# A change to a kernel

A Trainium2 kernel in raw Bass. Each change is traced through the code before it is run; then its result is given, and at the end why.

## The inputs

From the reference program:

~~~python
D_MODEL = 1024
BATCH = 1
SEQ = 256
DEPTH = 1
D_MIX = D_MODEL
ATTN_WIDTH = D_MIX // 2
HGRN_WIDTH = D_MIX - ATTN_WIDTH
ATTN_HEAD_DIM = 64
N_Q_HEADS = ATTN_WIDTH // ATTN_HEAD_DIM
N_KV_HEADS = 2
KV_WIDTH = N_KV_HEADS * ATTN_HEAD_DIM
WINDOW = 128
ATTN_BLOCK = 128
HGRN_HEAD_DIM = 128
N_HGRN_HEADS = HGRN_WIDTH // HGRN_HEAD_DIM
HGRN_CHUNK = 64
N_EXPERTS = 32
TOP_K = 4
D_EXPERT = D_MODEL
SWIGLU_LIMIT = 7.0
SWIGLU_ALPHA = 1.702
LN_EPS = 1e-5
RMS_EPS = 1e-6
DEEPNORM_ALPHA = (2.0 * DEPTH) ** 0.25
DEEPNORM_BETA = (8.0 * DEPTH) ** -0.25
IN_WIDTHS = (ATTN_WIDTH, KV_WIDTH, KV_WIDTH, HGRN_WIDTH, HGRN_WIDTH, HGRN_WIDTH, HGRN_WIDTH, HGRN_WIDTH)
IN_COLS = sum(IN_WIDTHS)
IN_SPLITS = tuple(int(c) for c in np.cumsum(IN_WIDTHS)[:-1])
kernel_name = 'hymba_swa_hgrn2_moe_encoder'
_drawn_inputs = setup_inputs
def setup_inputs(seed: int = 0) -> dict:
    key = jax.random.key(seed)
    ks = jax.random.split(key, 20)
    f32 = jnp.float32
    nrm = lambda k, shape, sc: jax.random.normal(k, shape, f32) * sc
    col_scale = jnp.concatenate([
        jnp.full((w,), sc, f32) for w, sc in zip(
            IN_WIDTHS, (1.0, 1.0, DEEPNORM_BETA, 1.0, DEEPNORM_BETA, 1.0, 1.0, 1.0))])
    return {
        'x': nrm(ks[0], (BATCH, SEQ, D_MODEL), 1.0),
        'emb_ln_g': 1.0 + nrm(ks[1], (D_MODEL,), 0.02),
        'emb_ln_b': nrm(ks[2], (D_MODEL,), 0.02),
        'w_in': nrm(ks[3], (DEPTH, D_MODEL, IN_COLS), D_MODEL ** -0.5) * col_scale,
        'attn_sink': nrm(ks[4], (DEPTH, N_Q_HEADS), 0.5),
        'hgrn_lb_logits': nrm(ks[5], (2, DEPTH + 1, HGRN_WIDTH), 0.1),
        'hgrn_norm_g': 1.0 + nrm(ks[6], (DEPTH, HGRN_WIDTH), 0.02),
        'w_out': nrm(ks[7], (DEPTH, D_MIX, D_MODEL), D_MIX ** -0.5 * DEEPNORM_BETA),
        'ln1_g': 1.0 + nrm(ks[8], (DEPTH, D_MODEL), 0.02),
        'ln1_b': nrm(ks[9], (DEPTH, D_MODEL), 0.02),
        'w_router': nrm(ks[10], (DEPTH, D_MODEL, N_EXPERTS), D_MODEL ** -0.5),
        'b_router': nrm(ks[11], (DEPTH, N_EXPERTS), 0.01),
        'w_up': nrm(ks[12], (DEPTH, N_EXPERTS, D_MODEL, 2 * D_EXPERT), D_MODEL ** -0.5),
        'b_up': nrm(ks[13], (DEPTH, N_EXPERTS, 2 * D_EXPERT), 0.01),
        'w_down': nrm(ks[14], (DEPTH, N_EXPERTS, D_EXPERT, D_MODEL), D_EXPERT ** -0.5 * DEEPNORM_BETA),
        'b_down': nrm(ks[15], (DEPTH, N_EXPERTS, D_MODEL), 0.01),
        'ln2_g': 1.0 + nrm(ks[16], (DEPTH, D_MODEL), 0.02),
        'ln2_b': nrm(ks[17], (DEPTH, D_MODEL), 0.02),
    }
def setup_inputs(seed=0):
    import zlib
    import numpy as np
    out = dict(_drawn_inputs(seed))
    spreads = {}
    factors = {'attn_sink': 4.59,
     'hgrn_norm_g': 4.64,
     'b_router': 2.935,
     'b_up': 8.0,
     'b_down': 8.0,
     'ln2_g': 2.864,
     'ln2_b': 2.874}
    for name, (base, spread) in spreads.items():
        noise = np.random.default_rng([zlib.crc32(name.encode()), seed]).standard_normal(out[name].shape)
        drawn = base * np.exp(spread * noise) if base else spread * noise
        out[name] = __import__('jax').numpy.asarray(drawn.astype(out[name].dtype))
    for name, factor in factors.items():
        out[name] = (out[name] * factor).astype(out[name].dtype)
    return out
~~~

## The kernel

This version passes the check below. Parts that the changes do not touch are left out, as marked.

~~~python
from contextlib import ExitStack
import concourse.bass as bass
from concourse import mybir
F32 = mybir.dt.float32
BF16 = mybir.dt.bfloat16
I32 = mybir.dt.int32
U32 = mybir.dt.uint32
ALU = mybir.AluOpType
ACT = mybir.ActivationFunctionType
AX_X = mybir.AxisListType.X
P = 128
TOPK = 4
WINDOW = 128
HG_CHUNK = 64
LIMIT, SIG_ALPHA = 7.0, 1.702
# ... lines 16 to 20 left out
def counted(eng, sem):
    state = {"n": 0}
    def tick(ins):
        state["n"] += 1
        ins.then_inc(sem, 1)
    def settle():
        eng.wait_ge(sem, state["n"])
# ... lines 28 to 31 left out
def encoder_layer(nc, x, emb_ln_g, emb_ln_b, w_in, attn_sink, hgrn_lb_logits, hgrn_norm_g, w_out,
                  ln1_g, ln1_b, w_router, b_router, w_up, b_up, w_down, b_down, ln2_g, ln2_b, out):
    D = x.shape[2]
    KT = D // P
    TT = x.shape[1] // P
    TOK = TT * P
    NE = w_router.shape[2]
    FF = w_down.shape[2]
# ... lines 40 to 42 left out
    HW = hgrn_norm_g.shape[1]
    NH = HW // P
    NC = TOK // HG_CHUNK
    NPASS = NE + TOK * TOPK // (SLOTS + 1) + 1
    NPASS += NPASS % 2
    UPC, DNC = KT // 2, KT // 4
    CHUNKS = UPC + DNC
    CW = 4 * FF
# ... lines 51 to 53 left out
    GI = {g[0]: n for n, g in enumerate(GROUPS)}
    UNITS = [(n, h) for n, _, w in GROUPS for h in range(w // 256)]
    UI = {u: i for i, u in enumerate(UNITS)}
    WBUF = 6
    with ExitStack() as ctx:
        def sb(name, shape, dt=F32):
            return ctx.enter_context(nc.sbuf_tensor(name, shape, dt))
        def sem(name):
            return ctx.enter_context(nc.semaphore(name))
        bank = [ctx.enter_context(nc.psum_tensor(f"bank{i}", [P, 512], F32)) for i in range(8)]
        ring = sb("ring", [P, CHUNKS, CW])
        halves = ring[:, :, :].rearrange("p c (a n) -> p (c a) n", a=2)
        wbuf = sb("wbuf", [P, WBUF // 2, 4096])
        hT = sb("hT", [P, KT, TOK])
        half = ring[:, :, :].rearrange("p c (a n) -> p (c a) n", a=4)
        def wide(i):
            return half[:, i, :]
# ... lines 71 to 80 left out
        ysb = wbuf[:, 0, 0:512]
        xT = wbuf[:, 0, 512:1024].rearrange("p (k s) -> p k s", k=KT)
        actT = wbuf[:, 0, 1024:1536]
        bup = wbuf[:, 0, 2048:3072]
        bup16 = bup.bitcast(BF16)
        braw = halves[0:3 * NE, 2, :]
        bsplit = halves[:, 3, 0:1024]
        bsplit16 = bsplit.bitcast(BF16)
        glu, lin, sig = (wbuf[:, 0, o:o + 512] for o in (1536, 3072, 3584))
        act_ = sig
        X = sb("X", [P, TT, D])
        route = hT[:, :, :].rearrange("p k n -> p (k n)")
        hot = route[:, 0:2 * TT * TOPK * NE].rearrange("p (m t j e) -> p m t j e", m=2, t=TT, j=TOPK)
        pick = route[:, 512:512 + TT * SLOTS].rearrange("p (t n) -> p t n", t=TT)
        gpick = route[:, 640:640 + TT * 2 * SLOTS].rearrange("p (t n) -> p t n", t=TT)
        keyp, gatep = (route[:, o:o + TT * NPASS].rearrange("p (t n) -> p t n", t=TT) for o in (1024, 1152))
        keyT = route[0:NE, 1280:1280 + TOK]
# ... lines 98 to 116 stand in the diff
        ones = sb("ones", [P, P])
        below = sb("below", [P, P])
        maskF = sb("maskF", [P, P])
        maskB = sb("maskB", [P, P])
        dist = sb("dist", [P, TT, TOK])
        iota_s = sb("iota_s", [P, 2, SLOTS])
        part = sb("part", [P, 1])
        epsc = sb("epsc", [P, 2])
        warm = sb("warm", [P, 1])
        normg = sb("normg", [P, HW])
        wr = sb("wr", [P, KT, NE])
        br = sb("br", [P, NE])
        sink = sb("sink", [P, HQ])
        rows = sb("rows", [32, P])
        embT = sb("embT", [P, 2, KT])
        lbt = sb("lbt", [P, 2, 2, NH])
        lb = sb("lb", [P, 2, NH])
        oml = sb("oml", [P, 2, NH])
        lbs = sb("lbs", [P, 2, NH])
        lbe = sb("lbe", [P, 2, 2, NH])
# ... lines 137 to 141 left out
        decay = sb("decay", [P, 2, NH * NC])
        ssq = sb("ssq", [P, TT, NH])
        rr = sb("rr", [P, TT, NH])
# ... lines 145 to 149 left out
        g4 = sb("g4", [P, TT, TOPK])
        gs = sb("gs", [P, TT])
        mask = sb("mask", [P, TT, NE])
        gate = sb("gate", [P, TT, NE])
        key = sb("key", [P, TT, NE])
        cnt = sb("cnt", [NE, 8])
        esel = sb("esel", [P, NPASS])
        base = sb("base", [NE, NPASS])
        plan = sb("plan", [1, NPASS + 2], I32)
        xg = dist[:, :, :].rearrange("p t n -> p (t n)")
        bsel = sb("bsel", [P, SLOTS], BF16)
        trio = sb("trio", [P, NE])
        putT = sb("putT", [P, TOK])
        names = ("x_in0 x_in1 emb_in rows_in ln1_in ln2_in par_in "
                 "wout_in bias_in braw_in bup_split bup_in zeroed consts h_ready lb_ps proj_done job_done logf_ready logf_in exps_in "
                 "k_ready var_ready std_ready zg_sig mx_ready prob_ready prob_shared rec_cat rms_std mix_half "
# ... lines 166 to 172 stand in the diff
        proj_read = [sem(f"proj_read{i}") for i in range(len(GROUPS))]
        job_read = [sem(f"job_read{i}") for i in range(4)]
        chunk_in = [sem(f"chunk_in{i}") for i in range(BUFS)]
        BATCH = [(t, g) for t in range(TT) for g in range(NG)]
        def two(kind, b):
            return [(kind, b, 0), (kind, b, 1)]
        def two_of(name):
            return [("proj", name, 0), ("proj", name, 1)]
        STEPS = [("hT", t, i) for t in range(TT) for i in range(2)]
        STEPS += two_of("qa") + [("proj", "kv", 0)] + two_of("zf0") + two("score", 0) + two("score", 1)
        STEPS += two_of("zf1") + two("pT", 0) + two("score", 2)
        STEPS += two_of("qh") + two("pT", 1) + two("score", 3)
        STEPS += [("proj", "ih", 0), ("pv", 0, 0), ("proj", "ih", 1)] + two("pT", 2) + two("kpT", 0)
        STEPS += [("proj", "zg", 0)] + two("kpT", 1) + two("aT", 0) + two("aT", 1) + two("pT", 3)
        STEPS += [("proj", "zg", 1), ("pv", 1, 0), ("kv", 0, 0), ("kv", 1, 0)]
        STEPS += [("kv", 0, 1), ("kv", 1, 1), ("mix", 1, (0, 0)), ("kv", 0, 2), ("kv", 1, 2), ("mix", 1, (0, 1))]
        STEPS += [("o", 0, 0), ("mix", 0, (0, 0)), ("mix", 0, (0, 1)), ("catT", 2, 0), ("o", 1, 0)]
        STEPS += [("mix", 0, (1, 0)), ("catT", 3, 0), ("mix", 0, (1, 1)), ("mix", 1, (1, 0)), ("mix", 1, (1, 1))]
        STEPS += two("x1T", 0) + [("logit", 0, 0)] + two("x1T", 1) + [("logit", 1, 0)]
        jobs = [x for x in STEPS if x[0] not in ("proj", "mix", "logit")]
        J = {j: n for n, j in enumerate(jobs)}
        def job_is_done(eng, j):
# ... lines 195 to 198 left out
            return bank[J[j] % 4]
        def read(ins, j):
            ins.then_inc(job_read[J[j] % 4], 1)
        def proj_bank(name, i):
            return bank[4 + 2 * (GI[name] % 2) + i]
        def kpt(d):
            return hg[d]["Dl"].rearrange("p (t n) -> p t n", t=TT)
        def a_of(d):
            return hg[d]["A"][:, 0:TT * NH * HG_CHUNK].rearrange("p (t h n) -> p t h n", t=TT, h=NH)
        def unit_is_done(eng, name, half=1):
            eng.wait_ge(s["proj_done"], UI[name, half if (name, 1) in UI else 0] + 1)
        def tiles_of(ap, c):
            return ap.rearrange("p (h c n) -> p c h n", h=2, c=2)[:, c]
        def pair(name, c):
            return proj_bank(name, c)[:, :].rearrange("p (h n) -> p h n", h=2)
        def chunk_of(d, i):
# ... lines 215 to 237 stand in the diff
                sp.dma_start(X[:, t, :], x_v[:, t, :]).then_inc(s[f"x_in{t}"], 16)
            for u, (name, h) in enumerate(UNITS):
                if u == WBUF:
                    for i in range(3):
                        sp.dma_start(braw[i * NE:(i + 1) * NE, :], b_up[0]).then_inc(s["braw_in"], 16)
                if u >= WBUF:
                    sp.wait_ge(s["proj_done"], u - WBUF + 1)
                if u == 2:
                    for i, v in enumerate((emb_ln_g, emb_ln_b)):
                        sp.dma_start(lnp[:, i, :], v.partition_broadcast(P)).then_inc(s["emb_in"], 16)
                c0 = GROUPS[GI[name]][1] + 256 * h
                sp.dma_start(w_raw(u).rearrange("p (k n) -> p k n", k=KT),
                             w_in_v[:, :, c0:c0 + 256]).then_inc(win_in[u % WBUF], 16)
            sp.wait_ge(s["proj_done"], 8)
            sp.wait_ge(s["bup_split"], 7)
            sp.dma_start(bup, bsplit).then_inc(s["bup_in"], 16)
            sp.wait_ge(s["proj_done"], len(UNITS) - 3)
            for g in range(NG):
                sp.dma_start(wbuf[g * DH:(g + 1) * DH, 1, :].rearrange("p (k n) -> p k n", k=QPG),
                             w_out[0][g * QPG * DH:(g + 1) * QPG * DH, :].rearrange("(k p) n -> p k n", p=DH)).then_inc(s["wout_in"], 16)
            sp.wait_ge(s["proj_done"], len(UNITS) - 1)
            sp.dma_start(wbuf[:, 2, :].rearrange("p (k n) -> p k n", k=4), w_out_v[:, 4:8, :]).then_inc(s["wout_in"], 16)
            for t in range(TT):
                job_is_read(sp, ("pv", t, 0))
            sp.dma_start(lnp[:, 0, :], ln1_g[0].partition_broadcast(P)).then_inc(s["ln1_in"], 16)
            sp.dma_start(lnp[:, 1, :], ln1_b[0].partition_broadcast(P)).then_inc(s["ln1_in"], 16)
            for n in (0, 2, 3):
                load_chunk(sp, n)
            sp.wait_ge(s["mix_half"], TT)
            load_chunk(sp, 6)
            sp.wait_ge(s["job_done"], J["o", 1, 0] + 1)
# ... lines 269 to 287 stand in the diff
                e = sp.value_load(plan[0:1, bass.ds(p, 1)], min_val=0, max_val=NE - 1)
                for c in range(CHUNKS):
                    sp.wait_ge(s["chunk_used"], p * CHUNKS + c + 1 - CHUNKS)
                    load_chunk(sp, FIXED * CHUNKS + c, e)
            for i, v in enumerate((ln2_g, ln2_b)):
                sp.dma_start(lnp[:, i, :], v[0].partition_broadcast(P)).then_inc(s["ln2_in"], 16)
            for t in range(TT):
                for n in range(2):
                    w = slice(n * D // 2, (n + 1) * D // 2)
                    sp.wait_ge(s["y_normed"], 2 * t + n + 1)
                    sp.dma_start(out_v[:, t, w], X[:, t, w]).then_inc(s["stored"], 16)
            sp.wait_ge(s["stored"], 16 * 2 * TT)
        @block.gpsimd
        def _(pool):
            link, _, _, _ = counted(pool, s["pool_step"])
# ... lines 303 to 306 left out
            link(g.memset(ident[:, :], 0.0))
            const(g.affine_select(out=ident[:, :], in_=ident[:, :], compare_op=ALU.not_equal, fill=1.0, base=0,
# ... lines 309 to 320 left out
            link(g.iota(dist[:, :, :], pattern=[[-P, TT], [1, TOK]], base=0, channel_multiplier=-1,
                        allow_small_or_imprecise_dtypes=True))
            link(g.affine_select(out=dist[:, :, :], in_=dist[:, :, :], compare_op=ALU.is_ge, fill=FAR,
                                 base=WINDOW, pattern=[[P, TT], [-1, TOK]], channel_multiplier=1))
            const(g.affine_select(out=dist[:, :, :], in_=dist[:, :, :], compare_op=ALU.is_ge, fill=-FAR,
                            base=WINDOW, pattern=[[-P, TT], [1, TOK]],
# ... lines 327 to 334 left out
            second, third = slice(NE, 2 * NE), slice(2 * NE, 3 * NE)
# ... lines 336 to 348 left out
        def _(act):
# ... lines 350 to 385 left out
            def sig_gate(d):
                name = f"zf{d}"
                unit_is_done(act, name)
                tick(a.activation(tiles_of(hg[d]["k"], 0), pair(name, 0), ACT.Sigmoid))
                a.activation(tiles_of(hg[d]["k"], 1), pair(name, 1), ACT.Sigmoid).then_inc(proj_read[GI[name]], 1)
# ... lines 391 to 400 left out
            def probs(b):
                act.wait_ge(s["mx_ready"], b + 1)
                for j in range(QPG):
                    sc = score[b % 2][:, j * TOK:(j + 1) * TOK]
# ... lines 405 to 427 left out
            tick(a.copy(tiles_of(q4, 0), pair("qa", 0)))
            a.copy(tiles_of(q4, 1), pair("qa", 1)).then_inc(proj_read[GI["qa"]], 1)
# ... lines 430 to 450 left out
            for t in range(TT):
                job_is_done(act, ("o", t, 0))
                for h in range(NH):
                    w = slice(h * P, (h + 1) * P)
                    ins = a.activation(scanm[:, t * HW + h * P:t * HW + (h + 1) * P], job_bank(("o", t, 0))[:, w], ACT.Square,
                                       accum_out=ssq[:, t, h:h + 1])
                    tick(ins)
                settle()
                a.activation(rr[:, t, :], ssq[:, t, :], ACT.Sqrt, bias=epsc[:, 1:2], scale=1.0 / P).then_inc(s["rms_std"], 1)
                if t == 0:
                    job_is_done(act, ("catT", 2, 0))
                    read(a.copy(hT[:, 4:8, 0:P], job_bank(("catT", 2, 0))[:, :].rearrange("p (k n) -> p k n", k=4)),
                         ("catT", 2, 0))
            ln_std(1, 0)
            turned("x1T", 0, 0)
            turned("x1T", 0, 1)
            ln_std(1, 1)
            turned("x1T", 1, 0)
            preload(ACT.Exp)
            act.wait_ge(s["top_ready"], 1)
# ... lines 471 to 479 stand in the diff
            def expert_pass(p, last=False):
                for n in range(2):
                    act.wait_ge(s["glu_ready"], 2 * p + n + 1)
                    w = slice(n * 256, n * 256 + 256)
                    a.activation(sig[:, w], glu[:, w], ACT.Sigmoid, scale=SIG_ALPHA).then_inc(s["sig_ready"], 1)
                if last:
# ... lines 486 to 497 stand in the diff
            act.wait_ge(s["bias_in"], 32)
            act.sem_inc(s["put_ready"], 1)
            act.sem_inc(s["y_ready"], 1)
            last_pass = act.value_load(plan[0:1, NPASS + 1:NPASS + 2], min_val=NE - 1, max_val=NPASS - 2)
            expert_pass(0)
            with act.Fori(1, last_pass) as p:
                expert_pass(p)
            expert_pass(last_pass, last=True)
            for t in range(TT):
                ln_std(2, t)
        @block.vector
        def _(dve):
            v = nc.vector
            link, tick, settle, vstate = counted(dve, s["dve_step"])
            def norm_stats(src, t):
                for h in range(2):
                    tick(v.bn_stats(st[:, t, h, :], src[:, t, h * 512:(h + 1) * 512]))
# ... lines 515 to 542 left out
            v.tensor_tensor(lbe[:, :, :, :], lbt[:, :, :, :],
                            lbs[:, :, :].unsqueeze(2).broadcast_to([P, 2, 2, NH]), ALU.subtract).then_inc(s["lbm_ready"], 1)
            dve.wait_ge(s["consts"], CONSTS)
            link(v.tensor_tensor(trio[:, :], ident[:, 0:NE], ident[:, NE:2 * NE], ALU.add))
            link(v.tensor_tensor(trio[:, :], trio[:, :], ident[:, 2 * NE:3 * NE], ALU.add))
# ... lines 548 to 560 left out
            for g in range(NG):
                for o in range(2):
                    tick(v.tensor_copy(kpad[o * DH:(o + 1) * DH, g, o, :], proj_bank("kv", 0)[g * DH:(g + 1) * DH, 0:TOK]))
            tick(v.tensor_copy(va[:, :, :], proj_bank("kv", 1)[:, 0:TOK].rearrange("p (t n) -> p t n", t=TT)))
            settle()
            dve.sem_inc(proj_read[GI["kv"]], 1)
            def cseq(ap):
                return ap.rearrange("p (c n) -> p c n", n=HG_CHUNK)
            def gates(d):
                dve.wait_ge(proj_read[GI[f"zf{d}"]], 1)
                B = hg[d]
                for h in range(NH):
                    w = slice(h * TOK, (h + 1) * TOK)
# ... lines 574 to 576 left out
            def rescaled(d):
                B = hg[d]
                dve.wait_ge(s["logf_in"], d + 1)
                way = slice(None, None, -1) if d else slice(None)
                link(v.tensor_tensor_scan(B["C"][:, way], scanm, B["C"][:, way], 0.0, ALU.mult, ALU.add))
                last, ref = (HG_CHUNK - 1, HG_CHUNK // 2) if d == 0 else (0, HG_CHUNK - 1 - HG_CHUNK // 2)
                C3 = cseq(B["C"])
                shape = [P, NH * NC, HG_CHUNK]
                v.tensor_tensor(cseq(B["A"]), C3, C3[:, :, ref:ref + 1].broadcast_to(shape),
                                ALU.subtract).then_inc(s["exps_in"], 1)
                v.tensor_tensor(cseq(B["Dl"]), C3[:, :, last:last + 1].broadcast_to(shape), C3,
                                ALU.subtract).then_inc(s["exps_in"], 1)
            def q_in():
                unit_is_done(dve, "qh")
                tick(v.tensor_copy(tiles_of(qhT, 0), pair("qh", 0)))
                tick(v.tensor_copy(tiles_of(qhT, 1), pair("qh", 1)))
                settle()
                dve.sem_inc(proj_read[GI["qh"]], 1)
            def scaled(d):
                B = hg[d]
                dve.wait_ge(s["k_ready"], 4 * d + 4)
                last = HG_CHUNK - 1 if d == 0 else 0
                tick(v.tensor_copy(decay[:, d, :], cseq(B["qe"])[:, :, last]))
# ... lines 600 to 605 left out
            def scores(b):
# ... lines 607 to 609 left out
                for h in range(2):
                    job_is_done(dve, ("score", b, h))
                    for q in range(2):
                        head = g * QPG + 2 * q + h
                        slope = 2.0 ** (-8.0 * (head + 1) / HQ)
                        ins = v.scalar_tensor_tensor(
                            out=score[b % 2][:, (2 * q + h) * TOK:(2 * q + h + 1) * TOK], in0=dist[:, t, :],
                            scalar=slope * DH ** 0.5, in1=job_bank(("score", b, h))[:, q * TOK:(q + 1) * TOK],
# ... lines 618 to 629 left out
            def shared(b):
# ... lines 631 to 634 left out
                v.tensor_tensor(sc, sc, rden[:, b % 2, :].unsqueeze(2).broadcast_to([P, QPG, TOK]),
                                ALU.mult).then_inc(s["prob_shared"], 1)
            def masked(d):
                for t in range(TT):
                    job_is_done(dve, ("aT", d, t))
                    read(v.copy_predicated(a_of(d)[:, t, :, :],
                                           (maskF, maskB)[d][:, 0:HG_CHUNK].bitcast(I32).unsqueeze(1).broadcast_to([P, NH, HG_CHUNK]),
                                           job_bank(("aT", d, t))[:, 0:NH * HG_CHUNK].rearrange("p (h n) -> p h n", h=NH)),
                         ("aT", d, t))
            def states(d, i):
# ... lines 645 to 648 left out
                else:
                    job_is_read(dve, ("kv", d, i - 1))
                    for h in range(NH):
                        w = slice(h * P, (h + 1) * P)
# ... lines 653 to 655 left out
                        if h < NH - 1:
# ... lines 657 to 686 left out
            dve.sem_inc(proj_read[GI["zg"]], 1)
# ... lines 688 to 690 left out
            for t in range(TT):
                dve.wait_ge(s["rms_std"], t + 1)
                link(v.reciprocal(rr[:, t, :], rr[:, t, :]))
                for h in range(NH):
# ... lines 695 to 699 left out
                dve.sem_inc(s["rec_cat"], 1)
                dve.sem_inc(job_read[J["o", t, 0] % 4], 1)
# ... lines 702 to 711 left out
            for t in range(TT):
                for n in range(2):
                    dve.wait_ge(s["mix_done"], 2 * t + n + 1)
                    w = slice(n * 512, n * 512 + 512)
# ... lines 716 to 721 left out
                for n in range(2):
                    w = slice(n * 512, n * 512 + 512)
# ... lines 724 to 734 left out
            dve.sem_inc(s["top_ready"], 1)
# ... lines 736 to 748 left out
            for t in range(TT):
                v.tensor_scalar(pick[:, t, :], iota_s[:, 0, :], key[:, t, 0:1], None, ALU.is_equal).then_inc(s["picked"], 1)
            v.tensor_copy(bsel[:, :], trio[:, 0:1].broadcast_to([P, SLOTS])).then_inc(s["picked"], 1)
# ... lines 752 to 761 left out
            for i in range(1, TOK // SLOTS):
# ... lines 763 to 766 left out
            tick(v.tensor_copy(keyT, bank[5][0:NE, 0:TOK]))
            for c in range(2):
                tick(v.tensor_copy(putT[c * SLOTS:c * SLOTS + NE, :], bank[5][0:NE, TOK:2 * TOK]))
# ... lines 770 to 780 left out
            dve.sem_inc(s["sel_ready"], 1)
            tick(v.tensor_scalar(ident_a[:, :], ident[:, :], DEEP_ALPHA, None, ALU.mult))
# ... lines 783 to 791 left out
            dve.sem_inc(s["plan_read"], 1)
            done = vstate["n"]
            def expert_pass(p, here, following, last=False):
                dve.wait_ge(s["put_ps"], p + 1)
                for t in range(TT):
                    v.tensor_scalar(gpick[:, t, :], iota_s[:, :, :].rearrange("p a n -> p (a n)"),
                                    keyp[:, t, here], gatep[:, t, here],
                                    ALU.is_equal, ALU.mult).then_inc(s["picked"], 1)
                dve.wait_ge(s["gath_done"], p + 1)
                dve.wait_ge(s["chunk_used"], p * CHUNKS + 1)
                for t in range(0 if last else TT):
                    v.tensor_scalar(pick[:, t, :], iota_s[:, 0, :], keyp[:, t, following], None,
                                    ALU.is_equal).then_inc(s["picked"], 1)
                if not last:
                    v.tensor_copy(bsel[:, :], esel[:, following].broadcast_to([P, SLOTS])).then_inc(s["picked"], 1)
                for n in range(2):
                    dve.wait_ge(s["chunk_used"], p * CHUNKS + UPC)
# ... lines 809 to 822 stand in the diff
            expert_pass(0, slice(0, 1), slice(1, 2))
            last_pass = dve.value_load(plan[0:1, NPASS + 1:NPASS + 2], min_val=NE - 1, max_val=NPASS - 2)
            with dve.Fori(1, last_pass) as p:
                expert_pass(p, bass.ds(p, 1), bass.ds(p + 1, 1))
            expert_pass(last_pass, bass.ds(last_pass, 1), None, last=True)
            _, t3, s3, _ = counted(dve, s["tail_step"])
            dve.wait_ge(s["ln2_in"], 32)
            for t in range(TT):
                for n in range(2):
                    dve.wait_ge(s["scat_done"], 2 * t + n + 1)
                    t3(v.bn_stats(st[:, t, n, :], bank[4 + 2 * t + n][:, :]))
                s3()
                v.bn_aggr(mv[:, t, :], st[:, t, :, :]).then_inc(s["var_ready"], 1)
            for t in range(TT):
                dve.wait_ge(s["var_ready"], 2 * TT + t + 1)
                for n in range(2):
                    w = slice(n * 512, n * 512 + 512)
# ... lines 840 to 844 left out
                for n in range(2):
                    w = slice(n * 512, n * 512 + 512)
# ... lines 847 to 849 left out
        def _(pe):
            mm = nc.tensor.matmul
            tr = nc.tensor.transpose
            pe.wait_ge(s["consts"], IDENT_CONSTS)
            def turn(b, src, tiles):
                for n, (t, k) in enumerate(tiles):
                    ins = tr(b[:, n * P:(n + 1) * P], src[:, t, k * P:(k + 1) * P], ident[:, :])
                return ins
            def keep_warm(b, n):
                for _ in range(n):
                    mm(b[:, 0:P], ident[:, :], ident[:, :], start=True, stop=True)
            WARM = {("hT", 0, 0): 14, ("x1T", 1, 0): 3, ("x1T", 1, 1): 4}
            def project(name, half):
                u, g = UI[name, half], GI[name]
                if half == 0 and g == 1:
                    pe.wait_ge(s["lbm_ready"], 1)
                if half == 0 and g >= 2:
# ... lines 867 to 875 left out
                tiles = [slice(i * P, (i + 1) * P) for i in range(2)]
                side_by = slice(half * 256, half * 256 + 256)
                if name in ("zf0", "zf1", "qh", "qa"):
                    ins = products([(proj_bank(name, c)[:, side_by], tiles[c], slice(0, TOK)) for c in range(2)])
                elif name == "kv":
                    products([(proj_bank(name, 0)[:, 0:TOK], tiles[0], slice(0, TOK))])
                    for t in range(TT):
                        ins = products([(proj_bank(name, 1)[:, tiles[t]], tiles[1], tiles[t])], columns=False)
                else:
                    ins = products([(proj_bank(name, t)[:, side_by], slice(0, 256), tiles[t]) for t in range(TT)],
                                   columns=False)
                ins.then_inc(s["proj_done"], 1)
            def mix_out(t, part_, n):
# ... lines 889 to 897 left out
                for k in range(4 * part_, 4 * part_ + 4):
                    ins = mm(bank[4 + 2 * t + n][:, :], (attT if part_ == 0 else hT)[:, k, t * P:(t + 1) * P],
                             wbuf[:, 1 + k // 4, (k % 4) * D + n * 512:(k % 4) * D + (n + 1) * 512],
# ... lines 901 to 903 left out
                elif n == 1:
                    ins.then_inc(s["mix_half"], 1)
            def chunk_rows(c):
                return slice(HG_CHUNK * (c % 2), HG_CHUNK * (c % 2) + HG_CHUNK)
            def recur(o, t):
                for d in range(2):
                    job_is_read(pe, ("aT", d, t))
                for h in range(NH):
                    w = slice(h * P, (h + 1) * P)
# ... lines 913 to 920 left out
                for h in range(NH):
                    w = slice(h * P, (h + 1) * P)
                    for n, (d, i) in enumerate(across):
                        c = chunk_of(d, i)
                        final = h == NH - 1 and all(chunk_of(*x) % 2 != c % 2 for x in across[n + 1:])
                        ins = mm(o[chunk_rows(c), w], hg[d]["qe"][:, h * TOK + c * HG_CHUNK:h * TOK + (c + 1) * HG_CHUNK],
                                 S(d, i - 1)[:, w], start=False, stop=final)
                return ins
            def scores_of(b):
                t, g = BATCH[b]
                for q in range(2):
                    for i in range(2):
                        r = slice(i * DH, (i + 1) * DH)
                        ins = mm(job_bank(("score", b, i))[:, q * TOK:(q + 1) * TOK], qaT[r, g * 2 + q, t * P:(t + 1) * P],
# ... lines 935 to 937 left out
            def chunk_states(i):
                for h in range(NH):
                    w = slice(h * P, (h + 1) * P)
                    for d in range(2):
# ... lines 942 to 944 left out
                        if h == NH - 1:
                            ins.then_inc(s["job_done"], 1)
            for step in STEPS:
# ... lines 948 to 975 left out
                if step == ("hT", 1, 0):
                    pe.wait_ge(s["rows_in"], 48)
                    tr(bank[7][:, 0:32], rows[:, :], ident[0:32, 0:32]).then_inc(s["lb_ps"], 1)
# ... lines 979 to 981 left out
                elif kind == "x1T":
                    pe.wait_ge(s["x1_ready"], 2 * d + i + 1)
                    ins = turn(b, X, [(d, 4 * i + k) for k in range(4)])
                elif kind == "catT":
                    pe.wait_ge(s["rec_cat"], d - 1)
                    ins = turn(b, rec, [(d - 2, k) for k in range(4)])
                elif kind == "score":
# ... lines 989 to 993 left out
                elif kind == "pT":
                    pe.wait_ge(s["prob_shared"], d + 1)
                    for q in range(2):
                        for kt in range(TT):
                            src = score[d % 2][:, (2 * i + q) * TOK + kt * P:(2 * i + q) * TOK + (kt + 1) * P]
                            ins = tr(b[:, q * TOK + kt * P:q * TOK + (kt + 1) * P], src, ident[:, :])
                elif kind == "pv":
# ... lines 1001 to 1008 left out
                elif kind == "kpT":
                    pe.wait_ge(s["kpT_ready"], d + 1)
                    for h in range(NH):
                        ins = tr(b[:, h * P:(h + 1) * P], hg[d]["kp"][:, h * TOK + i * P:h * TOK + (i + 1) * P], ident[:, :])
                elif kind == "aT":
                    pe.wait_ge(s["aT_ready"], 2 * d + 2)
                    for h in range(NH):
                        for c in (0, 1):
                            w = slice(h * TOK + (2 * i + c) * HG_CHUNK, h * TOK + (2 * i + c + 1) * HG_CHUNK)
                            ins = mm(b[chunk_rows(c), h * HG_CHUNK:(h + 1) * HG_CHUNK], hg[d]["krel"][:, w], hg[d]["qrel"][:, w],
                                     start=True, stop=True)
                elif kind == "kv":
# ... lines 1021 to 1025 left out
                elif kind == "o":
# ... lines 1027 to 1037 left out
            def places():
                pe.wait_ge(s["gate_ready"], 1)
                pe.wait_ge(s["ex_ready"], 1)
                for t in range(TT):
                    tr(bank[5][0:NE, t * P:(t + 1) * P], key[:, t, :], ident[:, :])
                    tr(bank[5][0:NE, TOK + t * P:TOK + (t + 1) * P], gate[:, t, :], ident[:, :])
                mm(bank[7][0:NE, 1:2], below[0:NE, 0:NE], cnt[:, 4:5], start=True, stop=True).then_inc(s["route_done"], 1)
            def passes():
                pe.wait_ge(s["sel_ready"], 1)
                for t in range(TT):
                    w = slice(t * P, (t + 1) * P)
                    o = slice(128 + t * NPASS, 128 + (t + 1) * NPASS)
                    mm(bank[6][:, o], keyT[:, w], esel[0:NE, :], start=True, stop=False)
                    mm(bank[6][:, o], ones[0:NE, :], base[:, :], start=False, stop=True)
                    mm(bank[6][:, 256 + t * NPASS:256 + (t + 1) * NPASS], putT[0:NE, w], esel[0:NE, :], start=True, stop=True)
                mm(bank[4][0:1, 0:NPASS], part[0:NE, 0:1], esel[0:NE, :], start=True, stop=True)
                mm(bank[4][0:1, NPASS:NPASS + 1], cnt[:, 4:5], ones[0:NE, 0:1], start=True, stop=True).then_inc(s["plan_ps"], 1)
            def gather():
                for t in range(TT):
                    for c in range(2):
                        ins = mm(bank[0][c * SLOTS:(c + 1) * SLOTS, :], pick[:, t, :], X[:, t, c * 512:(c + 1) * 512],
                                 start=(t == 0), stop=(t == TT - 1))
                ins.then_inc(s["gath_done"], 1)
# ... lines 1061 to 1067 stand in the diff
                    r = slice((q % 2) * SLOTS, (q % 2 + 1) * SLOTS)
                    ins = mm(bank[4 + q][:, :], putT[r, (q // 2) * P:(q // 2 + 1) * P], ysb[r, :], start=start, stop=last)
                    if last:
                        ins.then_inc(s["scat_done"], 1)
            def residual():
# ... lines 1073 to 1091 stand in the diff
                            ins = mm(bank[n][c * SLOTS:(c + 1) * SLOTS, :], xT[:, k, :],
                                     wk[:, o:o + 512], start=(k == 0), stop=(k == KT - 1))
                    if k % 2 == 1:
                        ins.then_inc(s["chunk_used"], 1)
                    if k == 0:
                        if isinstance(p, int) and p == 0:
                            places()
                            pe.wait_ge(s["bup_in"], 16)
                        for n in range(2):
                            for c in range(2):
                                mm(bank[n][c * SLOTS:(c + 1) * SLOTS, :], bsel[:, :],
                                   bup16[:, c * FF + n * 512:c * FF + (n + 1) * 512], start=False, stop=False)
                    if isinstance(p, int) and (p, k) == (0, 4):
                        passes()
                    if last and k == 3:
                        put_back(p)
            def put_back(p):
                if isinstance(p, int) and p == 0:
                    pe.wait_ge(s["plan_read"], 1)
                pe.wait_ge(s["y_ready"], p + 1)
                pe.wait_ge(s["put_ready"], p + 1)
                scatter(start=isinstance(p, int) and p == 0)
                if isinstance(p, int) and p == RESIDUAL:
                    residual()
            def expert_pass(p, last=False):
                hidden(p, last)
                if not last:
                    put_back(p)
                pe.wait_ge(s["picked"], NPICK * p + TT + 1 + TT)
                for t in range(TT):
                    ins = tr(bank[2][:, t * P:(t + 1) * P], gpick[:, t, :], ident[:, :])
# ... lines 1123 to 1150 stand in the diff
            keep_warm(bank[0], 4)
            pe.wait_ge(s["picked"], TT + 1)
            gather()
            pe.sem_inc(s["put_ps"], 1)
            keep_warm(bank[1], 3)
            gather_turned(0)
# ... lines 1157 to 1164 stand in the diff
                expert_pass(p)
            expert_pass(last_pass, last=True)
            pe.wait_ge(s["y_ready"], npass + 1)
            pe.wait_ge(s["put_ready"], npass + 1)
            scatter(last=True)
_INS = ['x', 'emb_ln_g', 'emb_ln_b', 'w_in', 'attn_sink', 'hgrn_lb_logits', 'hgrn_norm_g', 'w_out', 'ln1_g', 'ln1_b',
        'w_router', 'b_router', 'w_up', 'b_up', 'w_down', 'b_down', 'ln2_g', 'ln2_b']
_OUTS = [((1, 256, 1024), 'float32')]
def kernel(**inputs):
    import numpy as _np
    import concourse.bacc as _bacc
    from concourse import mybir as _mybir
    from concourse.bass_utils import run_bass_kernel_spmd as _run
    nc = _bacc.Bacc("TRN2", target_bir_lowering=False, num_devices=1)
    arrays, args = {}, []
    for name in _INS:
# ... lines 1181 to 1183 left out
    for i, (shape, dtype) in enumerate(_OUTS):
# ... lines 1185 to 1190 left out
~~~

## The check

Each version is built for the chip and then run in the instruction-level simulator with its race detector on. The run must end, and the outputs must be finite and agree with the reference within bounds. A version can fail by a data race, a semaphore race, a deadlock, NaN or inf, wrong values, a read of memory that it has not written, or a refusal by the build. The simulator fills memory that was never written with NaN and refuses most reads of bytes that still belong to an earlier tile.

## Change 1, to the kernel above

~~~diff
--- before.py
+++ after.py
@@ -98,19 +98,21 @@
         dlt = route[0:NE, 1536:1536 + 3 * NPASS].rearrange("p (i n) -> p i n", i=3)
         def w_raw(u):
             return wbuf[:, u % WBUF // 2, u % 2 * 2048:(u % 2 + 1) * 2048]
-        lncat = sb("lncat", [P, 2 * TT * D])
+        tail_mem = sb("tail_mem", [P, 4 * NH * TOK + 2 * TT * D])
+        lncat = tail_mem[:, 4 * NH * TOK:]
         lnp = lncat[:, 0:2 * D].rearrange("p (i n) -> p i n", i=2)
         kpad = lnp[:, 0, :].rearrange("p (g o n) -> p g o n", g=NG, o=2)
         attT = lncat[:, 2 * D:3 * D].rearrange("p (k n) -> p k n", n=TOK)
         rec = lncat[:, 3 * D:4 * D].rearrange("p (t n) -> p t n", t=TT)
-        mixa = sb("mixa", [P, 4 * NH * TOK])
+        mixa = tail_mem[:, 0:4 * NH * TOK]
         qhT = mixa[:, 0:1024]
         ih = mixa[:, 3072:4096].rearrange("p (t n) -> p t n", t=TT)
         gz = mixa[:, 2048:3072].rearrange("p (t n) -> p t n", t=TT)
         qaT = mixa[:, 1024:2048].rearrange("p (j n) -> p j n", j=HQ // 2)
-        side = [wbuf[:, 1, :], mixa[:, :], wbuf[:, 2, :], lncat[:, :]]
-        BUFS = CHUNKS + len(side)
+        BUFS = CHUNKS + 4
         FIXED = NE - 2
+        DOUBLE = 3 * CHUNKS
+        FINE = (UPC - 1, CHUNKS - 1)
         va = sb("va", [P, TT, P])
         ident = sb("ident", [P, P])
         ident_a = sb("ident_a", [P, P])
@@ -166,7 +168,7 @@
                  "mix_done hT_params x1_ready logit_done top_ready g4_ready mask_ready gate_ready "
                  "rank_done ex_ready route_done key_ready sel_ready plan_ps plan_ready lbm_ready lb_exp "
                  "kpT_ready aT_ready S_ready chunk_used picked put_ps gath_done xg_ready xT_ps actT_ps "
-                 "scat_done plan_read put_ready xT_ready actT_ready y_ready glu_ready sig_ready act_ready "
+                 "scat_done plan_read put_ready xT_ready actT_ready y_ready glu_ready lin_ready sig_ready act_ready "
                  "y_normed stored dve_step act_step pool_step tail_step").split()
         s = {n: sem(n) for n in names}
         win_in = [sem(f"win_in{i}") for i in range(WBUF)]
@@ -215,23 +217,39 @@
             return i if d == 0 else NC - 1 - i
         w_in_v = w_in[0].rearrange("(k p) n -> p k n", p=P)
         w_out_v = w_out[0].rearrange("(k p) n -> p k n", p=P)
-        up_v = w_up[0].rearrange("e (j p a) n -> e j p (a n)", p=P, a=2)
+        up_v = w_up[0].rearrange("e (j p a) n -> e j p (a n)", p=P, a=4)
         dn_v = w_down[0].rearrange("e (i p a) n -> e i p (a n)", p=P, a=4)
         x_v = x[0].rearrange("(t p) n -> p t n", p=P)
         out_v = out[0].rearrange("(t p) n -> p t n", p=P)
         block = ctx.enter_context(nc.Block())
-        def buffer(n):
+        ring8, wbuf8 = (m[:, :, :].rearrange("p c n -> p (c n)") for m in (ring, wbuf))
+        def buffer(n, units=1):
             b = n % BUFS
-            return ring[:, b, :] if b < CHUNKS else side[b - CHUNKS]
+            home, at = (ring8, b) if b < CHUNKS else (wbuf8, b - CHUNKS + 1) if b < CHUNKS + 2 else (tail_mem, b - CHUNKS - 2)
+            return home[:, at * CW:(at + units) * CW]
+        def joined(n):
+            return DOUBLE <= n < FIXED * CHUNKS and n % CHUNKS < UPC
+        def pieces(n):
+            if n >= FIXED * CHUNKS and n % CHUNKS in FINE:
+                return slice(0, CW // 2), slice(CW // 2, CW)
+            return (slice(0, CW),)
+        landed, seen = {}, [0] * BUFS
+        for n in range(FIXED * CHUNKS):
+            by = (n - n % 2 if joined(n) else n) % BUFS
+            seen[by] += not (joined(n) and n % 2)
+            landed[n] = (by, 16 * seen[by])
         def load_chunk(sp, n, e=None):
             c = n % CHUNKS
-            if e is None:
-                src = (up_v[n // CHUNKS, c] if c < UPC else dn_v[n // CHUNKS, c - UPC])
-            elif c < UPC:
-                src = up_v[bass.ds(e, 1), c].rearrange("a p n -> (a p) n")
+            if c >= UPC:
+                src = dn_v[n // CHUNKS, c - UPC] if e is None else dn_v[bass.ds(e, 1), c - UPC].rearrange("o p n -> (o p) n")
             else:
-                src = dn_v[bass.ds(e, 1), c - UPC].rearrange("o p n -> (o p) n")
-            sp.dma_start(buffer(n), src).then_inc(chunk_in[n % BUFS], 16)
+                w = slice(c % 2 * CW, (c % 2 + 1) * CW)
+                src = up_v[n // CHUNKS, c // 2, :, w] if e is None else \
+                    up_v[bass.ds(e, 1), c // 2, :, w].rearrange("o p n -> (o p) n")
+            for w in pieces(n):
+                sp.dma_start(buffer(n)[:, w], src[:, w]).then_inc(chunk_in[n % BUFS], 16)
+        def load_two(sp, n):
+            sp.dma_start(buffer(n, 2), up_v[n // CHUNKS, n % CHUNKS // 2]).then_inc(chunk_in[n % BUFS], 16)
         @block.sync
         def _(sp):
             for t in range(TT):
@@ -269,19 +287,24 @@
             for n in (4, 5):
                 load_chunk(sp, n)
             sp.wait_ge(s["rec_cat"], TT)
-            for n in (1, 7):
+            for n in (1, 8):
                 load_chunk(sp, n)
             sp.wait_ge(s["zeroed"], 1)
             for c in range(2):
                 sp.dma_start(ysb[c * SLOTS:c * SLOTS + NE, :], b_down[0][:, c * 512:(c + 1) * 512]).then_inc(s["bias_in"], 16)
             sp.wait_ge(s["mix_done"], 2 * TT)
-            load_chunk(sp, 8)
+            load_chunk(sp, 7)
             sp.wait_ge(s["job_done"], J["catT", 3, 0] + 1)
             sp.wait_ge(s["x1_ready"], 2 * TT)
             load_chunk(sp, 9)
             for n in range(BUFS, (FIXED + 1) * CHUNKS):
-                sp.wait_ge(s["chunk_used"], n - BUFS + 1)
-                load_chunk(sp, n)
+                if joined(n):
+                    if n % 2 == 0:
+                        sp.wait_ge(s["chunk_used"], n + 1 - BUFS + 1)
+                        load_two(sp, n)
+                else:
+                    sp.wait_ge(s["chunk_used"], n - BUFS + 1)
+                    load_chunk(sp, n)
             sp.wait_ge(s["plan_ready"], 3)
             npass = sp.value_load(plan[0:1, NPASS:NPASS + 1], min_val=NE, max_val=NPASS - 1)
             with sp.Fori(NE - 1, npass) as p:
@@ -471,9 +494,10 @@
             for t in range(TT):
                 a.activation(g4[:, t, :], m8[:, t, 0:TOPK], ACT.Exp, bias=nm0[:, t:t + 1],
                              accum_out=gs[:, t:t + 1]).then_inc(s["g4_ready"], 1)
-            def tokens_in(p):
+            def tokens_out(p):
                 act.wait_ge(s["gath_done"], p + 1)
                 a.copy(xg, bank[0][:, :]).then_inc(s["xg_ready"], 1)
+            def tokens_in(p):
                 act.wait_ge(s["xT_ps"], p + 1)
                 a.copy(xT.rearrange("p (c i) s -> p i c s", c=2),
                        bank[1][:, :].rearrange("p (i c s) -> p i c s", i=4, c=2)).then_inc(s["xT_ready"], 1)
@@ -486,12 +510,15 @@
                     preload(ACT.Sqrt)
                 act.wait_ge(s["put_ps"], p + 2)
                 a.copy(putT[:, :], bank[2][:, 0:TOK]).then_inc(s["put_ready"], 1)
+                if not last:
+                    tokens_out(p + 1)
                 act.wait_ge(s["actT_ps"], p + 1)
                 a.copy(actT, bank[3][:, :]).then_inc(s["actT_ready"], 1)
                 if not last:
                     tokens_in(p + 1)
                 act.wait_ge(s["chunk_used"], (p + 1) * CHUNKS)
                 a.copy(ysb, bank[2][:, :]).then_inc(s["y_ready"], 1)
+            tokens_out(0)
             tokens_in(0)
             preload(ACT.Sigmoid)
             act.wait_ge(s["plan_ready"], 3)
@@ -809,14 +836,14 @@
                     pair = bank[n][:, :].rearrange("p (f two) -> p f two", two=2)
                     w = slice(n * 256, n * 256 + 256)
                     v.tensor_scalar(glu[:, w], pair[:, :, 0], LIMIT, None, ALU.min).then_inc(s["glu_ready"], 1)
-                    v.tensor_scalar(lin[:, w], pair[:, :, 1], LIMIT, -LIMIT, ALU.min, ALU.max).then_inc(s["dve_step"], 1)
+                    v.tensor_scalar(lin[:, w], pair[:, :, 1], LIMIT, -LIMIT, ALU.min, ALU.max).then_inc(s["lin_ready"], 1)
                 for n in range(2):
                     w = slice(n * 256, n * 256 + 256)
-                    dve.wait_ge(s["dve_step"], done + 4 * p + 2 + n)
+                    dve.wait_ge(s["lin_ready"], 2 * p + n + 1)
                     dve.wait_ge(s["glu_ready"], 2 * p + n + 1)
                     v.scalar_tensor_tensor(out=lin[:, w], in0=lin[:, w], scalar=1.0, in1=glu[:, w],
                                            op0=ALU.add, op1=ALU.mult).then_inc(s["dve_step"], 1)
-                    dve.wait_ge(s["dve_step"], done + 4 * p + 3 + n)
+                    dve.wait_ge(s["dve_step"], done + 2 * p + n + 1)
                     dve.wait_ge(s["sig_ready"], 2 * p + n + 1)
                     v.tensor_tensor(act_[:, w], lin[:, w], sig[:, w], ALU.mult).then_inc(s["act_ready"], 1)
             dve.wait_ge(s["plan_ready"], 3)
@@ -1061,7 +1088,7 @@
             def gather_turned(p):
                 pe.wait_ge(s["xg_ready"], p + 1)
                 for i in range(4):
-                    ins = tr(bank[1][:, i * P:(i + 1) * P], xg[:, i // 2 * 256 + i % 2:(i // 2 + 1) * 256:2], ident[:, :])
+                    ins = tr(bank[1][:, i * P:(i + 1) * P], xg[:, i::4], ident[:, :])
                 ins.then_inc(s["xT_ps"], 1)
             def scatter(start=False, last=False):
                 for q in range(4):
@@ -1073,19 +1100,21 @@
                 for q in range(4):
                     mm(bank[4 + q][:, :], ident_a[:, :], X[:, q // 2, (q % 2) * 512:(q % 2 + 1) * 512], start=False, stop=False)
             NPICK, RESIDUAL = 2 * TT + 1, 1
-            def weights(p, c):
+            def weights(p, c, half=0):
                 if isinstance(p, int):
-                    n = p * CHUNKS + c
-                    pe.wait_ge(chunk_in[n % BUFS], 16 * (n // BUFS + 1))
-                else:
-                    n = FIXED * CHUNKS + c
-                    pe.wait_ge(chunk_in[n % BUFS], 16 * p + 16)
-                return buffer(n)
+                    if half == 0:
+                        by, count = landed[p * CHUNKS + c]
+                        pe.wait_ge(chunk_in[by], count)
+                    return buffer(p * CHUNKS + c)
+                if c in FINE:
+                    pe.wait_ge(chunk_in[c], 32 * p + 16 + 16 * half)
+                elif half == 0:
+                    pe.wait_ge(chunk_in[c], 16 * p + 16)
+                return buffer(FIXED * CHUNKS + c)
             def hidden(p, last):
                 pe.wait_ge(s["xT_ready"], p + 1)
                 for k in range(KT):
-                    if k % 2 == 0:
-                        wk = weights(p, k // 2)
+                    wk = weights(p, k // 2, k % 2)
                     for n in range(2):
                         for c in range(2):
                             o = k % 2 * 2 * FF + c * FF + n * 512
@@ -1123,28 +1152,31 @@
                 ins.then_inc(s["put_ps"], 1)
                 if last:
                     keep_warm(bank[3], 12)
+                if not last:
+                    pe.wait_ge(s["picked"], NPICK * p + 2 * TT + 2 + TT)
+                    pe.wait_ge(s["glu_ready"], 2 * p + 1)
+                    pe.wait_ge(s["lin_ready"], 2 * p + 1)
+                    gather()
                 pe.wait_ge(s["act_ready"], 2 * p + 2)
                 for i in range(4):
                     ins = tr(bank[3][:, i * P:(i + 1) * P], act_[:, i::4], ident[:, :])
                 ins.then_inc(s["actT_ps"], 1)
                 if not last:
-                    pe.wait_ge(s["picked"], NPICK * p + 2 * TT + 2 + TT)
-                    gather()
+                    gather_turned(p + 1)
                 else:
                     keep_warm(bank[0], 4)
                 pe.wait_ge(s["actT_ready"], p + 1)
                 pe.wait_ge(s["put_ready"], p + 2)
                 for i in range(DNC):
-                    wk = weights(p, UPC + i)
                     for a in range(4):
+                        if a % 2 == 0:
+                            wk = weights(p, UPC + i, a // 2)
                         at = a * P + i * SLOTS
                         for c in range(2):
                             ins = mm(bank[2][c * SLOTS:(c + 1) * SLOTS, :], actT[:, at:at + SLOTS],
                                      wk[:, a * D + c * 512:a * D + (c + 1) * 512],
                                      start=(i == 0 and a == 0), stop=(i == DNC - 1 and a == 3))
                     ins.then_inc(s["chunk_used"], 1)
-                    if i == 0 and not last:
-                        gather_turned(p + 1)
             for t in range(TT):
                 for hh in range(2):
                     job_is_read(pe, ("x1T", t, hh))
@@ -1157,8 +1189,8 @@
             keep_warm(bank[0], 3)
             for p in range(FIXED):
                 expert_pass(p)
-            for n in range(FIXED * CHUNKS, (FIXED + 1) * CHUNKS):
-                pe.sem_inc(chunk_in[n % BUFS], 16 * (FIXED - n // BUFS))
+            for c in range(CHUNKS):
+                pe.sem_inc(chunk_in[c], (32 if c in FINE else 16) * FIXED - 16 * seen[c])
             npass = pe.value_load(plan[0:1, NPASS:NPASS + 1], min_val=NE, max_val=NPASS - 1)
             last_pass = pe.value_load(plan[0:1, NPASS + 1:NPASS + 2], min_val=NE - 1, max_val=NPASS - 2)
             with pe.Fori(FIXED, last_pass) as p:
~~~

### Trace

1. Hunks in order.
 - `tail_mem` [P, 8192] now holds `mixa` (first 4096) and `lncat` (last 4096). `side` goes; `DOUBLE` = 18 and `FINE` = (3, 5) are new.
 - New semaphore `lin_ready`.
 - `up_v` gets a=4. `buffer` and `load_chunk` are rewritten; `joined`, `pieces`, `landed` and `load_two` are new.
 - SP: chunks 7 and 8 swap places; joined loads; pieces in passes from 30 on.
 - ACT: `tokens_out` is split off and comes before the `actT` copy.
 - DVE: `lin_ready` takes over from part of `dve_step`.
 - PE: stride-4 transposes into bank 1; new `weights`; `gather` and `gather_turned` move earlier; new `sem_inc` amounts.

2. Sizes. KT=8, TT=2, NE=32, UPC=4, DNC=2, CHUNKS=6, CW=4096, BUFS=10, FIXED=30; SLOTS is taken as 64 from the bank rows (its line is left out). `tail_mem` is the sum of the two old tensors, so SBUF does not grow.

3. Which memory is each buffer? b=0..5 are the ring; 6 and 7 are `wbuf8` units 1 and 2; 8 is `mixa`; 9 is `lncat`. Formerly 7 was `mixa` and 8 was `wbuf` unit 2. The diff loads 8 after `rec_cat` >= TT, where `mixa` was loaded before, and 7 after `mix_done` >= 4, which ends the reads of `w_out` in `wbuf[:, 2]`. The swap matches the new homes.

4. Does a joined load stay in one home? Joined pairs begin at even n with n%6 = 0 or 2, so b is 0, 2, 4, 6 or 8, and pairs 0-1, 2-3, 4-5 (ring), 6-7 (wbuf units 1, 2) and 8-9 (tail_mem) are contiguous. n=18: b=8, the whole of tail_mem, waiting `chunk_used` >= 18+1-10+1 = 10, so chunks 0..9 are consumed; tenants 8 and 9 are free. n=20: b=0, wait 12, tenants 10 and 11 free. n=176 is joined only if 176%6 = 2, true: b=6, wait 168. All safe. PE needs nothing later than chunk n-9 to reach that count, so no cycle arises.

5. Do rows of `w_up` still meet the right tokens? Chunk c takes j=c//2 and columns (c%2)*4096 on, so k = 2c + k%2 is row (k//4)*512 + 4p + k%4. `xg[:, i::4]` turned gives out[p, c*64+s] = x[s, c*512+4p+i]. The `xT` copy puts it at k = 4c+i. That equals row (k//4)*512 + 4p + k%4. The pairing is right.

6. Counts on `chunk_in` in the fixed passes. n=18 adds one to seen[8], and landed[19] = (8, same count). PE waits the even buffer's semaphore for both halves; every count is fed by one DMA, issued after the former tenant was consumed. `load_two` increments `chunk_in[n % BUFS]`, which is `by`. These agree.

7. Rebase before the loop: `sem_inc(chunk_in[c], (32 or 16)*30 - 16*seen[c])`. After it, with all fixed loads landed, the base is 480 or 960. PE has met every `landed` wait by then. Pass 30 then waits 496 for plain c; one DMA gives 16. Closed for plain c.

8. PE order in `expert_pass`. `gather` for p+1 overwrites bank 0, which DVE reads for n=0; it waits `glu_ready` and `lin_ready` >= 2p+1, both incremented by those reads. `picked` needs 5p+8: 3 at the start, 5 per pass, then 2+2+1. That agrees. `pick` is rewritten by DVE only after `gath_done`. Bank 1 is rewritten by `gather_turned(p+1)` after `act_ready` >= 2p+2, and DVE's second `lin` was finished for that product. No hole.

9. Cycle between ACT and PE? ACT: sig, putT copy, `tokens_out(p+1)` waiting `gath_done` >= p+2, then `actT`. PE: put transpose, gather, act transposes, `gather_turned` waiting `xg_ready` >= p+2, then `actT_ready`. PE's gather needs only DVE, whose picks wait on `gath_done` >= p+1. ACT's wait is therefore met, then PE's. `xg` was last read by transposes counted in `xT_ps` >= p+1, awaited earlier by ACT. No deadlock.

10. DVE counts. `dve_step` now gets one increment per n, so `done + 2*p + n + 1` is met exactly by the product just issued. `lin_ready` 2p+n+1 is fed by DVE alone, in order. Correct.

11. FINE pieces. For n >= 180 and c in (3, 5), `load_chunk` runs `for w in pieces(n): sp.dma_start(buffer(n)[:, w], src[:, w]).then_inc(chunk_in[n % BUFS], 16)`: two DMAs of [128, 2048], back to back, on one semaphore with no wait between. PE waits `32 * p + 16 + 16 * half`. At p=30, c=3: base 960, first wait 976, second 992.

12. Can the wait for 976 be met by anything but the first piece's 16? The Trainium skill's DMA page says each of up to 16 engines posts its own +1 and the engines finish independently, and that two DMAs in flight sharing one semaphore can satisfy a 16-step wait before the first has landed. Here both pieces spread 128 partitions over 16 engines. Fifteen engines of piece one plus one early engine of piece two make 976 while 8 partitions of `buffer[:, 0:2048]` are still stale. PE then runs k=6 on those bytes.

13. Does some other line order the pieces? SP waits `chunk_used` once, before both. The same queue does not help: the page on DMA says completion is not FIFO per issuing engine. The second wait, 992, covers everything, but the k=6 matmuls (and a=0,1 of the down chunk c=5) come before it. The printed multi-DMA waits elsewhere, such as `bias_in` 32 and `ln2_in` 32, ask for the full sum, so this intermediate wait is new in kind.

14. How often? Static chunks 183 and 185 (pass 30) and every later pass in the `Fori`, so every run issues it. In passes 0..29 `pieces` gives one slice, so the fault starts at pass 30.

15. Remaining place: `lnp` for ln2 lies in `lncat`, buffer 9, last used by chunk 179. SP has waited `chunk_used` >= 181 or more in its last loop before that load. Closed.

16. Weighing: layout, pairing, PSUM order and counts hold. The one fault is the wait at 32p+16 that increments of either piece can meet, a semaphore race in each pass from 30 on. Values may well come out right if pieces finish in order, and a detector that takes one queue's DMAs as ordered would let it through; that is the remaining chance. The forecast is a semaphore race on `chunk_in[3]`.

Verdict before the run: it fails with a semaphore race (chance of passing: 29 in 100).

### Result

The version failed with a semaphore race.

~~~text
SemaphoreRace: PE (I-4780) waits for semaphore $194 chunk_in3 >= 976, which can be met by SP (I-349) (incremented it to 144) and also by SP (I-350) (incremented it to 160): on hardware the wait may pass after either.
~~~

## Trying a fix

Step 12 found this fault: I-349 and I-350 are the two pieces of chunk 183 on `chunk_in3`, moving it from 128 to 144 and 160; PE's rebase of 832 makes 976. `c = 5` shares it. Each second piece needs its own semaphore.

~~~diff
--- before.py
+++ after.py
@@ -176,4 +176,5 @@
         job_read = [sem(f"job_read{i}") for i in range(4)]
         chunk_in = [sem(f"chunk_in{i}") for i in range(BUFS)]
+        fine_in = {c: sem(f"fine_in{c}") for c in FINE}
         BATCH = [(t, g) for t in range(TT) for g in range(NG)]
         def two(kind, b):
@@ -247,6 +248,6 @@
                 src = up_v[n // CHUNKS, c // 2, :, w] if e is None else \
                     up_v[bass.ds(e, 1), c // 2, :, w].rearrange("o p n -> (o p) n")
-            for w in pieces(n):
-                sp.dma_start(buffer(n)[:, w], src[:, w]).then_inc(chunk_in[n % BUFS], 16)
+            for half, w in enumerate(pieces(n)):
+                sp.dma_start(buffer(n)[:, w], src[:, w]).then_inc(fine_in[c] if half else chunk_in[n % BUFS], 16)
         def load_two(sp, n):
             sp.dma_start(buffer(n, 2), up_v[n // CHUNKS, n % CHUNKS // 2]).then_inc(chunk_in[n % BUFS], 16)
@@ -1107,8 +1108,8 @@
                         pe.wait_ge(chunk_in[by], count)
                     return buffer(p * CHUNKS + c)
-                if c in FINE:
-                    pe.wait_ge(chunk_in[c], 32 * p + 16 + 16 * half)
-                elif half == 0:
+                if half == 0:
                     pe.wait_ge(chunk_in[c], 16 * p + 16)
+                elif c in FINE:
+                    pe.wait_ge(fine_in[c], 16 * p + 16)
                 return buffer(FIXED * CHUNKS + c)
             def hidden(p, last):
@@ -1191,5 +1192,7 @@
                 expert_pass(p)
             for c in range(CHUNKS):
-                pe.sem_inc(chunk_in[c], (32 if c in FINE else 16) * FIXED - 16 * seen[c])
+                pe.sem_inc(chunk_in[c], 16 * (FIXED - seen[c]))
+            for c in FINE:
+                pe.sem_inc(fine_in[c], 16 * FIXED)
             npass = pe.value_load(plan[0:1, NPASS:NPASS + 1], min_val=NE, max_val=NPASS - 1)
             last_pass = pe.value_load(plan[0:1, NPASS + 1:NPASS + 2], min_val=NE - 1, max_val=NPASS - 2)
~~~

Each semaphore now gets one DMA per pass from 30 on. Both start that phase from 480, so each wait for `16 * p + 16` needs its own piece. SP reloads only after `chunk_used`, which follows both PE waits. Two more semaphores are needed, and the message's $194 leaves room below 256. The remaining risk is a second fault that the race hid, in the joined loads or in the reordered gather. Chance of passing: 85 in 100.

The patched version passed the check.

The run confirms that `fine_in` removes the race and that no second fault shows in this check; the patched version was not run on a chip. It cures the fault: each half has its own full count of 16. It gives up no overlap or part of the change and costs two semaphores. Room for them was inferred from $194 and the build bore it out. The joined loads and the reordered gather passed only together.

## Why change 1 failed

The deciding rule is on the Trainium skill's DMA page: each engine posts its own +1 and engines finish independently, so with two DMAs in flight on one semaphore an intermediate value does not tell which bytes landed. By that page a chip is exposed to stale weights; not run. The kernel before the change issued one DMA per buffer turn, the next only after `chunk_used`.

The trace in hindsight. The forecast was right, and by the right cause. Steps 11 and 12 decided it, and step 13 rightly refused the shared queue as an order.

The result settles step 16's doubt whether the detector would take one queue's DMAs as ordered: here it did not. The patched version keeps the buffers, the joined loads, the split halves and the earlier gather, and passes, in line with steps 3 to 10 as far as the check goes. Step 2 took SLOTS as 64 with its line left out; the finding does not rest on it.

To carry over. When a change splits one load into several DMAs so that a consumer can start on the first part, check whether they share a semaphore and whether any wait asks for less than their full sum; parts that are in flight together and awaited separately each need their own semaphore. One semaphore is enough where every wait asks for the full sum, or where the later part is issued only after the wait for the earlier part has passed or after the earlier part's full count has arrived.
